# A change to a kernel

A Trainium2 kernel in raw Bass. Each change is traced through the code before it is run; then its result is given, and at the end why.

## The inputs

From the reference program:

~~~python
D_MODEL = 1024
BATCH = 1
SEQ = 256
DEPTH = 2
CHUNK = 64
EPS = 1e-6
ROPE_BASE = 10000.0
RET_HEADS = 4
RET_DIM = 128
RET_VDIM = 128
ATT_HEADS = 8
ATT_DIM = 64
ATT_LEFT_CHUNKS = 8
REL_CLIP = 128
REL_SIZE = CHUNK - 1 + REL_CLIP + 1
SB_HEADS = 16
SB_DIM = 64
SB_BLOCK = 128
N_EXPERTS = 16
N_GROUPS = 4
TOP_K = 2
D_EXPERT = 512
N_EVEN = (DEPTH + 1) // 2
N_ODD = DEPTH // 2
RET_W = RET_HEADS * RET_DIM
RET_VW = RET_HEADS * RET_VDIM
ATT_W = ATT_HEADS * ATT_DIM
EVEN_IN = 2 * RET_W + 2 * RET_VW + 3 * ATT_W
EVEN_MIX = RET_VW + ATT_W
EVEN_SPLITS = (RET_W, 2 * RET_W, 2 * RET_W + RET_VW, 2 * RET_W + 2 * RET_VW,
               2 * RET_W + 2 * RET_VW + ATT_W, 2 * RET_W + 2 * RET_VW + 2 * ATT_W)
SB_W = SB_HEADS * SB_DIM
ODD_IN = 3 * SB_W
HEAD_DIM = 64
ROPE_DIM = HEAD_DIM // 4
ROPE_THETA = 500000.0
Q_BLOCK = 128
FOX_HEADS = D_MODEL // (2 * HEAD_DIM)
NSA_HEADS = D_MODEL // (2 * HEAD_DIM)
NSA_KV_GROUPS = 2
NSA_HPG = NSA_HEADS // NSA_KV_GROUPS
def setup_inputs(seed=0):
    out = dict(first_inputs(seed))
    for name, value in second_inputs(seed + 1).items():
        if name != "x":
            out[name + "_2"] = value
    return out
def setup_inputs(seed=0):
    import zlib
    import numpy as np
    out = dict(_drawn_inputs(seed))
    spreads = {}
    factors = {'att_q_norm_g': 8.0,
     'att_k_norm_g': 3.837,
     'ev_cmp_pos_k_2': 29.431,
     'ev_cmp_pos_v_2': 4.089,
     'od_lambda_2': 8.0,
     'od_subln_g_2': 64.0,
     'att_rel_bias': 3.241}
    for name, (base, spread) in spreads.items():
        noise = np.random.default_rng([zlib.crc32(name.encode()), seed]).standard_normal(out[name].shape)
        drawn = base * np.exp(spread * noise) if base else spread * noise
        out[name] = __import__('jax').numpy.asarray(drawn.astype(out[name].dtype))
    for name, factor in factors.items():
        out[name] = (out[name] * factor).astype(out[name].dtype)
    return out
~~~

## The kernel

This version passes the check below. Parts that the changes do not touch are left out, as marked.

~~~python
import concourse.bass as bass
from concourse import mybir
from contextlib import ExitStack
import numpy as np
F32 = mybir.dt.float32
F32R = mybir.dt.float32r
I32 = mybir.dt.int32
ALU = mybir.AluOpType
ACT = mybir.ActivationFunctionType
AX = mybir.AxisListType
S, D = 256, 1024
TB = S // 128
KD = D // 128
CHUNK = 64
RET_HEADS, RET_DIM = 4, 128
ATT_HEADS = 8
HD = 64
EXPERTS, GROUPS, PER_GROUP, D_EXP = 16, 4, 4, 512
D_FF = 2816
EVEN_IN, ODD_IN, EV_IN, OD_IN = 3584, 3072, 2848, 3072
# ... lines 21 to 23 left out
RING = 3
TILE = 2048
SPLITS = 3
# ... lines 27 to 29 left out
FFN_STEPS = D_FF // FFN_STEP
PASSES = GROUPS
# ... lines 32 to 34 left out
MEM_ORDER = [("k", 0), ("v", 0), ("v", 1), ("k", 1)]
EVEN_ORDER = [0, 1, 4, 5, 2, 6, 3]
PASS_TILES = 6 * PER_GROUP
EV_ORDER = [3, 4, 5, 0, 1, 2]
class Count:
    def __init__(self, sem, at=0):
        self.sem, self.at, self.n = sem, at, 0
    def up(self):
        self.n += 1
        return self.sem, 1
    def now(self):
        return self.sem, self.at + self.n
class Plan:
    def __init__(self):
        self.tiles, self.chunks, self.turns, self.splits = [], [], {}, []
# ... lines 50 to 54 left out
    def tile(self, user="pe", split=True):
# ... lines 56 to 59 left out
            t["order"] = self.pe_tiles
# ... lines 61 to 78 left out
        self.chunks.append(dict(q=len(self.chunks), tile=tile, ready=ready, evac=evac, done=self.evac[evac]))
        return len(self.chunks) - 1
    def turn(self, name, items):
        self.turns[name] = (self.n_turns, items)
        self.n_turns += items
def make_plan():
    p = Plan()
    st = {"ada": [], "mem": []}
# ... lines 87 to 97 left out
    def ada(count):
        for _ in range(count):
            j = len(st["ada"])
            st["ada"].append(p.tiles_of(2, user="sum" if j in SUMMED else "ada"))
# ... lines 102 to 104 left out
    def mem():
        st["mem"].append(p.tile(user="mem"))
# ... lines 107 to 117 left out
    for l in range(2):
        p.turn(f"mem{l}", KD)
    p.turn("a0h1", KD)
    for j in range(7):
        group("even_in", "act")
        ada(ADA_EVEN.count(j))
    ada(ADA_A0)
    for j in range(2):
# ... lines 126 to 132 stand in the diff
        group("odd_in", "act", then=mem if j == 1 else lambda: None)
        ada(1 <= j <= ADA_ODD)
# ... lines 135 to 141 stand in the diff
            st["cmp"] = p.tiles_of(2, split=False)
        group("ev_in", "act", min(512, EV_IN - 512 * j))
    p.turn("b0sparse", 8)
    p.turn("b0forget", 8)
    proj("ev_out", D, "dve")
    mem()
# ... lines 148 to 159 left out
def build(nc, a, out):
    plan, st = make_plan()
    tiles, chunks, turns = plan.tiles, plan.chunks, plan.turns
    ctx = ExitStack()
    with ctx:
# ... lines 165 to 176 left out
        X = sb("x_state", [128, TB, D])
        NB = sb("normed", [128, TB, D])
        PR = sb("projected", [128, TB * EVEN_IN])
        QK = sb("qk_features", [128, 16, S])
        AUX = sb("aux", [128, 3072])
# ... lines 182 to 186 left out
        CS = sb("constants", [128, a["consts"].shape[1]])
        GM = sb("feature_gains", [128, 12, KD])
        MOD = sb("modulation", [128, 2, 48])
        SCL = sb("gain_times_scale", [128, 4, KD])
# ... lines 191 to 195 left out
        RW = sb("router_w", [128, KD, EXPERTS])
        RB = sb("router_b", [128, EXPERTS])
        SCR = sb("scratch", [128, 8, 384])
        ST = sb("small", [128, 320])
        VAR = sb("variance", [128, 32])
        ROOT = sb("root", [128, 32])
        RSD = sb("reciprocal_root", [128, 32])
        SS = sb("square_sums", [128, 8])
        PART = sb("partial_variance", [128, 4])
        EPS_ = sb("epsilon", [128, 1])
# ... lines 206 to 219 left out
        ident, ones = CS[:, 0:128], CS[:, 256:384]
        before = CS[:, 128:256]
        strict = CS[:, 128:512]
        upto = CS[:, 512:640]
        after = CS[:, 640:768]
# ... lines 225 to 236 left out
        bias = AUX[:, :].rearrange("p (h n) -> p h n", h=ATT_HEADS)
        HT = QK[:, 0:8, :]
# ... lines 239 to 247 left out
        B = [PS[:, i, :] for i in range(8)]
# ... lines 249 to 254 left out
        high_ready, split_ready = sem("weights_high_ready"), sem("weights_split")
# ... lines 256 to 260 left out
        copied = {"act": sem("chunk_taken_by_act"), "dve": sem("chunk_taken_by_dve")}
        ada_used, ada_copied, ada_summed = sem("ada_weights_used"), sem("ada_strips_copied"), sem("ada_summed")
        mem_used, mem_taken = sem("mem_weights_used"), sem("mem_keys_values_taken")
        mod_ready = sem("mod_in_psum")
        mod_taken = sem("mod_taken")
        c_loaded = sem("c_and_a_chunk_loaded")
        turned = sem("transposed")
        turn_taken = [sem("transposed_taken_by_act"), sem("transposed_taken_by_dve")]
# ... lines 269 to 273 left out
        squares = sem("squares_summed")
        var_ready, root_ready, normed = sem("variance_ready"), sem("root_ready"), sem("normed")
        x_ready, consts_made = sem("x_ready"), sem("constants_made")
# ... lines 277 to 296 left out
        scales_ready, gains_loaded, b1_mixed = sem("scales_ready"), sem("gains_loaded"), sem("b1_mixed")
        ask_act, told_act = sem("asked_of_act"), sem("done_by_act")
        plan_ready = sem("routing_ready")
        router_ready = sem("router_products")
# ... lines 301 to 305 left out
        NAMES = ["silu", "hidden", "turned", "turned_high", "turned_split", "y_high", "y_taken", "scattered", "multiplied", "added",
                 "used"]
        moe = {n: sem("moe_" + n) for n in NAMES[:-1]}
# ... lines 309 to 323 left out
        rows_high, rows_by_vector = sem("token_rows_high"), sem("token_rows_by_vector")
        PRR, SCRR, AUXR, NBR = [rounded(name, n) for name, n in (("projected", 5632), ("scratch", 3072), ("aux", 3072),
# ... lines 326 to 328 left out
        NH = [SCRR[:, 2048:3072], AUXR[:, 2048:3072]]
        NL = [NBR[:, tb * D:(tb + 1) * D] for tb in range(TB)]
        CHOSEN = PRR[:, 4096:4352].rearrange("p (t n) -> p t n", t=TB)
        SEL = CHOSEN.bitcast(F32)
# ... lines 333 to 338 stand in the diff
        FUS = [PR[:, 1536 + 256 * i:1792 + 256 * i] for i in range(2)]
        HHL = PARTS[:, 0:4096].rearrange("p (i k n) -> p k i n", i=2, k=KD)
        FHH, FHL = PARTS[:, 4096:4608], PARTS[:, 4608:5120]
        def slot(n):
            return W[:, n % RING, :]
# ... lines 344 to 352 left out
            s = tiles[n]["split"]
            return [ap.rearrange("p (k n) -> p k n", k=k) for ap in (high(s), low(s))]
        HIGH_AHEAD, LOW_AHEAD = {"a0": (4, 5), "b0": ()}, {"a0": (4, 6), "b0": ()}
        PASS_ORDER = [("g", 0), ("u", 0), ("g", 1), ("u", 1), ("d", 0), ("g", 2), ("u", 2), ("d", 1),
# ... lines 357 to 476 left out
        def _(eng):
# ... lines 478 to 490 left out
            def load(n, src):
                for i in range(2):
                    free(n, i)
                    load_half(n, i, src)
# ... lines 495 to 498 left out
            def ada(count=1):
# ... lines 500 to 509 left out
                eng.wait_ge(weights_used, tiles[plan.splits[s]]["order"] + 1)
# ... lines 511 to 513 left out
            def mem():
                kind, l = MEM_ORDER[loaded_mems[0]]
                load(st["mem"][loaded_mems[0]], a[{"k": "ca_wk_2", "v": "ca_wv_2"}[kind]][l])
                loaded_mems[0] += 1
            def stream(name, w):
                for j, (ts, _) in enumerate(st[name]):
                    group(ts, w[j])
            mats = {"g": "exp_w_gate", "u": "exp_w_up", "d": "exp_w_down"}
            def expert_source(l, kind, group, e, half):
                w = a[mats[kind]][l].rearrange("(g e) i x p n -> g e i x p n", e=PER_GROUP)
                return w[group, e, half]
            def experts(l):
                base = st[f"moe{l}"]
                first_split = tiles[base]["split"]
                for n in range(base - RING, base):
                    if "split" in tiles[n]:
                        eng.wait_ge(split_ready, 2 * tiles[n]["split"] + 2)
                    else:
                        eng.wait_ge({"ada": ada_used, "mem": mem_used}[tiles[n]["user"]], tiles[n]["order"] + 1)
                with eng.Fori(0, PASSES) as g:
                    for i, (kind, e) in enumerate(PASS_ORDER):
                        for half in range(2):
                            n = base + 2 * i + half
                            src = expert_source(l, kind, g, e, half)
                            for x in range(2):
                                eng.wait_ge(split_ready, 2 * (first_split + 2 * i + half - RING) + x + 1 + g * 2 * PASS_TILES)
                                load_half(n, x, src)
            def overflow(l):
                base = st[f"moe{l}"]
                eng.wait_ge(plan_ready, 2 * l + 1)
                over = eng.value_load(FLAG[0:1, 0:1], min_val=0, max_val=1)
                group = eng.value_load(FLAG[0:1, 1:2], min_val=0, max_val=GROUPS - 1)
                with eng.If(over == 1):
                    eng.wait_ge(split_ready, 2 * (tiles[base + PASSES * PASS_TILES + SPLITS - 1]["split"] + 1))
                    for i, (kind, e) in enumerate(PASS_ORDER):
                        for half in range(2):
                            n = 2 * i + half
                            if n >= RING:
                                eng.wait_ge(ovf[l]["used"], n - RING + 1)
# ... lines 553 to 556 left out
            def feed_forward(l):
                base = st[f"ffn{l}"]
# ... lines 559 to 563 left out
                first_split = tiles[base]["split"]
                if tiles[base - 1]["user"] == "mem":
                    eng.wait_ge(mem_used, tiles[base - 1]["order"] + 1)
                with eng.Fori(0, (FFN_STEPS - 1) // 2) as it:
                    for j in range(6):
                        n = base + 2 + j
                        src = source(j % 3, it * 2 + 1 + j // 3)
# ... lines 571 to 627 left out
        def _(eng):
# ... lines 629 to 636 left out
                eng.wait_ge(split_ready, 2 * (tiles[n]["split"] + 1))
# ... lines 638 to 652 left out
            def stay_busy(bank, count):
                for _ in range(count):
                    eng.matmul(B[bank][:, :], FILL[:, :], FILL[:, :].unsqueeze(1).to_broadcast([128, 4, 128]),
                               start=True, stop=True, skip_group_check=True)
            def turn(name, source, busy=()):
                first, items = turns[name]
                for i in range(items):
                    x = first + i
                    if i >= 4 and busy:
                        stay_busy(4, busy[i - 4])
                    if x >= 4:
                        eng.wait_ge(turn_taken[x % 2], (x - 4) // 2 + 1)
                    for tb in range(TB):
                        mm = eng.transpose(B[x % 4][:, tb * 128:(tb + 1) * 128], source(i, tb), ident)
                    mm.then_inc(*trn.up())
            def turns_taken(name):
                first, items = turns[name]
                for e in range(2):
                    eng.wait_ge(turn_taken[e], (first + items) // 2)
# ... lines 672 to 719 left out
                              (high(tiles[t]["split"])[:, 0:4 * n], low(tiles[t]["split"])[:, 0:4 * n])]
# ... lines 721 to 730 left out
            def project(name, width=lambda j: 512, between=lambda j: None, fresh=None, halfway=lambda j: None):
                for j, (ts, qs) in enumerate(st[name]):
                    group(ts, qs, width(j), None if j else fresh, lambda: halfway(j))
                    between(j)
            def ada_part(j, i, bank):
                if j in IN_SPLITS:
                    n = IN_SPLITS.index(j)
                    if i == 0:
                        eng.wait_ge(chunk_loaded[n], 16 + 32)
                    w = (IN_HIGH, IN_LOW)[i][:, (len(st["even_in"]) * 2 - 3 + n) % SPLITS, :]
                else:
                    t = st["ada"][j][i]
                    loaded(t)
                    w = slot(t)
                w = w.rearrange("p (k n) -> p k n", k=4)
                for k in range(4):
                    mm = eng.matmul(B[bank][32 * k:32 * (k + 1), :], CF[:, 4 * i + k:4 * i + k + 1].to_broadcast([128, 32]),
                                    w[:, k, :], start=i == 0, stop=i == 1, skip_group_check=True)
                mm.then_inc(ada_used, 1)
            def ada_parts(j, bank):
                for i in range(2):
                    ada_part(j, i, bank)
            def modulate(j, bank, after=0, at=0):
                acc, bank = ACC[j % 2], B[bank]
                if j in SUMMED:
                    column = ones[:, 0:1]
                    eng.wait_ge(ada_summed, 2 * (tiles[st["ada"][j][1]]["order"] + 1))
                else:
                    column = one_in_32
                    eng.wait_ge(ada_copied, STRIPS.index(j) + 1)
                if after:
                    eng.wait_ge(mod_taken, after)
                if (j % 12) // 2 in (2, 5):
                    mm = eng.matmul(bank[:, :], column.to_broadcast([128, 128]), acc, start=True, stop=True)
                else:
                    for i in range(4):
                        mm = eng.matmul(bank[:, at + i:at + i + 1], acc[:, i * 128:(i + 1) * 128], column,
                                        start=True, stop=True)
                mm.then_inc(mod_ready, 1)
# ... lines 770 to 785 left out
            def turn_normed(name, busy=()):
                normed_n[0] += 1
                eng.wait_ge(normed, normed_n[0])
                turn(name, lambda i, tb: NB[:, tb, i * 128:(i + 1) * 128], busy)
# ... lines 790 to 978 left out
            def scatter(m, taken, sources):
                for c in range(4):
                    h, tb = c // 2, c % 2
                    backs = [BACK[:, back * S + tb * 128:back * S + (tb + 1) * 128] for back, _ in sources]
                    for i, (_, y) in enumerate(sources):
                        eng.matmul(B[4 + c][:, :], backs[i], YH[:, y * D + h * 512:y * D + (h + 1) * 512],
                                   start=i == 0, stop=False)
                    if c == 0:
                        eng.wait_ge(m["y_taken"], taken)
                    for i, (_, y) in enumerate(sources):
# ... lines 989 to 1001 stand in the diff
                eng.matmul(B[7][:, 4:8], ones, hot[:, 0, :], start=True, stop=False)
                eng.matmul(B[7][:, 4:8], before, hot[:, 1, :], start=False, stop=True)
                eng.matmul(B[7][:, 8:12], ones, hot[:, 0, :], start=True, stop=False)
                eng.matmul(B[7][:, 8:12], ones, hot[:, 1, :], start=False, stop=True).then_inc(router_ready, 1)
# ... lines 1006 to 1013 stand in the diff
                combine_weights()
                stay_busy(0, 6)
                eng.wait_ge(mod_taken, 16 + 8 * l)
                first_split = tiles[base]["split"]
                with eng.Fori(0, PASSES) as p:
                    def wait_tile(i):
                        eng.wait_ge(split_ready, p * 2 * PASS_TILES + 2 * (first_split + i + 1))
                        return high(first_split + i), low(first_split + i)
                    experts_pass(moe, p + PASSES * l, p + 5 * l, wait_tile, False)
# ... lines 1023 to 1118 left out
                            mm.then_inc(feature_turned, 2)
                    features_wait(RET_HEADS)
# ... lines 1121 to 1134 stand in the diff
            turn_normed("a1h1", (2, 2, 2, 2))
            def in_odd(j):
                if 2 <= j:
                    modulate(14 + j, 2 + j % 2, 13 + j)
# ... lines 1139 to 1142 left out
            eng.wait_ge(mod_taken, 20)
            P1 = pview(ODD_IN)
            eng.wait_ge(copied["act"], chunks[st["odd_in"][-1][1][-1]]["done"])
# ... lines 1146 to 1148 left out
            def stick_scores(t):
# ... lines 1150 to 1152 left out
                for to, keys, asks in ((slice(0, 256), slice(0, 128), slice(0, 256)),
                                       (slice(256, 384), slice(128, 256), slice(128, 256))):
                    for e in range(2):
                        rows = slice(HD * e, HD * (e + 1))
# ... lines 1157 to 1160 left out
            for t in range(STICKS + 2):
# ... lines 1162 to 1173 left out
                if t >= 2:
# ... lines 1175 to 1180 left out
                    for e in range(2):
                        h, rows = 2 * (t - 2) + e, slice(HD * e, HD * (e + 1))
                        v = [P1[:, jb, 2048 + HD * h:2048 + HD * (h + 1)] for jb in range(TB)]
                        eng.matmul(B[6][rows, 0:256], v[0], A[:, e, 0:256], start=True, stop=False)
                        mm = eng.matmul(B[6][rows, 128:256], v[1], A[:, e, 256:384], start=False, stop=True)
                    mm.then_inc(stick_valued, 1)
                if t in (2, 4, 6, 8):
                    modulate(19 + t // 2, 7, 19 + t // 2)
# ... lines 1189 to 1198 stand in the diff
            HC = ST[:, 0:60]
            def sparse_source(i, tb):
# ... lines 1201 to 1297 left out
                s0, f0 = tiles[base]["split"], FFN_STEPS * l
# ... lines 1299 to 1364 left out
        def _(eng):
# ... lines 1366 to 1375 left out
            def splits(end):
                while at_split[0] < end:
                    s = at_split[0]
                    at_split[0] += 1
                    t = tiles[plan.splits[s]]
                    for i in range(2):
                        eng.wait_ge(w_loaded[t["slot"]][i], t["loaded"])
                        if s >= SPLITS and i == 0:
                            eng.wait_ge(weights_used, tiles[plan.splits[s - SPLITS]]["order"] + 1)
                        eng.activation(half_of(high(s), i, t["size"]), half_of(slot(t["n"]), i, t["size"]), ACT.Copy)\
                           .then_inc(high_ready, 1)
# ... lines 1387 to 1391 left out
            def take_turned(name, dst, affine=None, split=False):
                first, items = turns[name]
                for i in range(items):
                    x = first + i
                    if x % 2 == 0:
                        eng.wait_ge(turned, x + 1)
                        if affine is None or affine(i) is None:
                            ins = eng.activation(dst(i), B[x % 4][:, 0:S], ACT.Copy)
                        else:
                            g, s = affine(i)
                            if s is None:
                                ins = eng.activation(dst(i), B[x % 4][:, 0:S], ACT.Copy, scale=g)
                            else:
                                ins = eng.activation(dst(i), B[x % 4][:, 0:S], ACT.Identity, scale=g, bias=s)
                        ins.then_inc(turn_taken[0], 1)
                    if split and i % 2 == 1:
                        high_features(i - 1, 2, (x + 1) // 2)
# ... lines 1409 to 1423 left out
                    last = min(end, tiles[ts[1]]["split"] + 3)
# ... lines 1425 to 1428 left out
            sq, warmed = [0], [0]
            def warm(function):
                warmed[0] += 1
                eng.activation(WARM[:, warmed[0] - 1:warmed[0]], EPS_[:, :], function)
            def square(dst, src, at):
                sq[0] += 1
                eng.activation(dst, src, ACT.Square, accum_out=SS[:, at:at + 1]).then_inc(squares, 1)
# ... lines 1436 to 1442 left out
            def norm_x(n):
                warm(ACT.Sqrt)
                for tb in range(TB):
                    if n:
                        eng.wait_ge(x_ready, 2 * n - 1 + tb)
                    elif tb == 0:
                        eng.wait_ge(x_loaded, 16)
                    square(NB[:, tb, :], X[:, tb, :], tb)
                    if n:
                        eng.wait_ge(squares, sq[0])
                        eng.activation(ROOT[:, tb:tb + 1], SS[:, tb:tb + 1], ACT.Sqrt, scale=1.0 / D, bias=EPS_[:, :])\
                           .then_inc(root_ready, 1)
# ... lines 1455 to 1460 stand in the diff
                eng.wait_ge(squares, sq[0])
                eng.activation(ROOT[:, to:to + 1], SS[:, sums:sums + 1], ACT.Sqrt, scale=1.0 / D,
                               bias=PART[:, part:part + 1]).then_inc(root_ready, 1)
            def norm_rows(places):
                seen = set()
                for i, (bank, h, tb, ready) in enumerate(places):
# ... lines 1467 to 1487 left out
            def norm_project(name, done):
                qs = [(q, j, tb) for j, (_, pair_) in enumerate(st[name]) for tb, q in enumerate(pair_)]
                warm(ACT.Sqrt)
                for j, (ts, _) in enumerate(st[name]):
                    splits(tiles[ts[1]]["split"] + 3)
                norm_rows(chunk_places(qs))
                norm_new_x(done)
            def await_ask():
                asked[0] += 1
                eng.wait_ge(ask_act, asked[0])
# ... lines 1498 to 1568 left out
            def experts_pass(m, P, G, l, y, used_at, high_at, exact):
# ... lines 1570 to 1615 left out
                eng.wait_ge(m["used"], used_at(2 * PLACE["d", 3] + 1))
                for h in range(2):
# ... lines 1618 to 1636 stand in the diff
                        for x in range(2):
                            eng.wait_ge(w_loaded[t["slot"]][x], t["loaded"] + p * (16 * PASS_TILES // RING))
                            if x == 0:
                                eng.wait_ge(weights_used, p * PASS_TILES + (t["order"] - SPLITS + 1))
                            eng.activation(half_of(high(t["split"]), x), half_of(slot(t["n"]), x), ACT.Copy)\
# ... lines 1642 to 1648 left out
            def feature(i):
                return HT[:, i, :]
            def copy_ada(j, bank):
                eng.wait_ge(ada_used, 2 * (STRIPS.index(j) + 1))
                eng.activation(ACC[j % 2], B[bank][:, :], ACT.Copy).then_inc(ada_copied, 1)
            def take_mem(m, halves):
                kind, l = MEM_ORDER[m]
# ... lines 1656 to 1679 left out
            end = tiles[st["even_in"][-1][0][1]]["split"] + 1
# ... lines 1681 to 1686 left out
                last = min(end, tiles[ts[1]]["split"] + 3)
# ... lines 1688 to 1711 left out
            def in_a0(t):
# ... lines 1713 to 1718 left out
                if t <= 3:
                    copy_ada(10 + t, 6)
                if t == 3:
                    eng.wait_ge(ada_used, 2 * (STRIPS.index(IN_SPLITS[-1]) + 1))
            copy_ada(9, 6)
            attention(Pairs("a0", P0), HIGH_AHEAD["a0"], in_a0)
# ... lines 1725 to 1737 stand in the diff
            take_project("odd_in", lambda j, tb: P1[:, tb, j * 512:(j + 1) * 512],
                         tiles[st["odd_in"][-1][0][1]]["split"] + 1)
            take_turned("a1qk", lambda i: QK[:, i, :], lambda i: (HD ** -0.5, None) if i < 8 else None)
            eng.preload_act_table_set("natural_log_exp_and_others")
            for t in range(STICKS + 3):
                if t < STICKS:
                    eng.wait_ge(stick_scored, t + 1)
                    g = stick_logs_at(t)
                    eng.activation(g, stick_banks(t), ACT.Abs).then_inc(*done.up())
                    eng.wait_ge(*done.now())
                    eng.activation(g, g, ACT.Exp, scale=-1.0).then_inc(*done.up())
                    eng.wait_ge(*done.now())
                    eng.activation(g, g, ACT.Ln, bias=1.0).then_inc(stick_log, 1)
# ... lines 1751 to 1755 left out
                if 2 <= t < STICKS + 2:
                    eng.wait_ge(stick_valued, t - 1)
                    eng.activation(HH[:, t - 2, :], B[6][:, 0:S], ACT.Copy).then_inc(stick_high, 1)
# ... lines 1759 to 1767 stand in the diff
            P2 = pview(EV_IN)
            first_split = tiles[st["ev_in"][0][0][0]]["split"]
            for j, (ts, qs) in enumerate(st["ev_in"]):
                lo = 512 * EV_ORDER[j]
                splits(first_split + (4, 6, 8, 10, 11, 12)[j])
                if j == 4:
                    eng.wait_ge(gates_summed, 1)
                    eng.activation(CT, B[2][:, 0:S], ACT.Copy).then_inc(gates_copied, 1)
# ... lines 1776 to 1797 left out
            for e in range(2):
                rows = slice(HD * e, HD * (e + 1))
# ... lines 1800 to 1810 left out
                s = tiles[st[f"caq{l}"][0]]["split"]
# ... lines 1812 to 1820 left out
            def feed_forward(l):
# ... lines 1822 to 1824 left out
                splits(tiles[st[f"caq{l}"][0]]["split"] + 5)
                base, f0 = tiles[st[f"ffn{l}"]], FFN_STEPS * l
# ... lines 1827 to 1859 left out
                end = tiles[st[f"ffn{l}"] + 3 * FFN_STEPS - 1]["order"] + 1
# ... lines 1861 to 1885 left out
        def _(eng):
# ... lines 1887 to 1889 left out
            def settle():
                eng.wait_ge(*vec.now())
# ... lines 1892 to 1894 left out
            def wide(ap, *shape):
                return ap.to_broadcast(list(shape))
# ... lines 1897 to 1900 left out
            def splits(end):
                while at_split[0] < end:
                    s = at_split[0]
                    at_split[0] += 1
                    n = plan.splits[s]
                    for i in range(2):
                        eng.wait_ge(high_ready, 2 * s + i + 1)
                        low_half(s, n, i, tiles[n]["size"])
# ... lines 1909 to 1912 left out
            def take_turned(name, dst, affine=None, split=False):
# ... lines 1914 to 1937 left out
            def normalise(src):
# ... lines 1939 to 1942 left out
                ins.then_inc(normed, 1)
            def norm_x():
                sqn[0] += TB
                for tb in range(TB):
                    roots[0] += 1
                    eng.wait_ge(root_ready, roots[0])
                    eng.reciprocal(RSD[:, tb:tb + 1], ROOT[:, tb:tb + 1]).then_inc(*vec.up())
# ... lines 1950 to 1963 stand in the diff
                        tmp = PR[:, (q % 4) * 512:(q % 4 + 1) * 512]
                        V(tmp, B[4 + q % 4][:, :], GB[:, gate, j * 512:(j + 1) * 512], ALU.mult).then_inc(copied["dve"], 1)
# ... lines 1966 to 1971 stand in the diff
            taken = copied["dve"]
            def low_parts(count, gain=None, first=0):
# ... lines 1974 to 1990 left out
            def add_normed(gain, places, done, new=True):
                seen = set()
                for i, (bank, h, tb) in enumerate(places):
# ... lines 1994 to 1997 left out
                    to = slice(h * 512, (h + 1) * 512)
                    V(NB[:, tb, to], B[bank][:, :], GB[:, gain, to], ALU.mult).then_inc(taken, 1)
                    if tb in seen:
# ... lines 2001 to 2005 left out
                        for x in range(2):
                            to = slice(x * 512, (x + 1) * 512)
# ... lines 2008 to 2026 left out
                splits(tiles[st[name][1][0][1]]["split"] + 3)
# ... lines 2028 to 2119 left out
            def copy_ada(j, bank):
                eng.wait_ge(ada_used, 2 * (STRIPS.index(j) + 1))
                eng.tensor_copy(ACC[j % 2], B[bank][:, :]).then_inc(ada_copied, 1)
# ... lines 2123 to 2128 left out
                    acc, t = ACC[j % 2], tiles[st["ada"][j][k // 4]]
# ... lines 2130 to 2144 left out
            def ada_take(j, bank, at=0):
                l, i = j // 12, j % 12
                if i == 4:
                    eng.wait_ge(gates_loaded, 16 * (l + 1))
                eng.wait_ge(mod_ready, j + 1)
                bank, to = B[bank], MOD[:, l, 4 * i:4 * i + 4]
                ada_taken[0] += 1
                if i // 2 in (2, 5):
                    g = GB[:, int(i // 2 == 5), (i % 2) * 512:(i % 2 + 1) * 512]
                    V(g, bank[:, :], g, ALU.add).then_inc(mod_taken, 1)
                else:
                    V(to, bank[:, at:at + 4], ABF[:, l, 4 * i:4 * i + 4], ALU.add).then_inc(mod_taken, 1)
                if i in (3, 9):
                    n = 2 * l + i // 6
                    eng.wait_ge(mod_taken, ada_taken[0])
                    at = 8 + 24 * (i // 6)
                    eng.scalar_tensor_tensor(out=SCL[:, n, :], in0=MOD[:, l, at:at + 8], scalar=1.0, in1=GM[:, n, :],
                                             op0=ALU.add, op1=ALU.mult).then_inc(scales_ready, 1)
            def route(l):
# ... lines 2164 to 2193 left out
                V(hot, mark, wide(gid.unsqueeze(2), 128, TB, GROUPS), ALU.is_equal).then_inc(groups_chosen, 1)
                base, rest = ST[:, 232:234], ST[:, 234:236]
                eng.tensor_scalar(base, gid, 8.0, float(SLOTS), ALU.add, ALU.mult).then_inc(*vec.up())
                settle()
                eng.tensor_scalar(rest, base, -1.0, float(SLOTS * (GROUPS - 1)), ALU.mult, ALU.add).then_inc(*vec.up())
                G = [SCR[:, tb, 0:64].rearrange("p (g j i) -> p g j i", g=4, j=4) for tb in range(TB)]
                E = [SCR[:, 2 + tb, 0:64].rearrange("p (g j i) -> p g j i", g=4, j=4) for tb in range(TB)]
                other = [wide(v4(sel)[:, tb].unsqueeze(2), 128, 4, 4, 4) for tb in range(TB)]
# ... lines 2202 to 2209 stand in the diff
                eng.tensor_reduce(pos, rk, AX.X, ALU.add).then_inc(*vec.up())
                settle()
                late, slot_in = ST[:, 230:232], ST[:, 236:238]
                eng.scalar_tensor_tensor(out=late, in0=pos, scalar=float(SLOTS), in1=rest, op0=ALU.is_ge, op1=ALU.mult)\
                   .then_inc(*vec.up())
                V(slot_in, pos, base, ALU.add).then_inc(*vec.up())
# ... lines 2216 to 2325 left out
            def add_scattered(m, l, n0):
                for c in range(4):
# ... lines 2328 to 2332 left out
                    eng.wait_ge(m["multiplied"], n)
                    xs = X[:, tb, h * 512:(h + 1) * 512]
# ... lines 2335 to 2352 stand in the diff
                        t = tiles[first["n"] + i]
                        for x in range(2):
                            eng.wait_ge(high_ready, p * 2 * PASS_TILES + (2 * t["split"] + x + 1))
                            low_half(t["split"], t["n"], x)
                    experts_pass(moe, p + PASSES * l, p + 5 * l, p,
                                 lambda i: p * PASS_TILES + (first["order"] + i + 1), low_at, False)
# ... lines 2359 to 2365 left out
            def feature(i):
# ... lines 2367 to 2389 left out
            def in_even(j):
# ... lines 2391 to 2404 left out
                if j == 3:
                    eng.wait_ge(a0_squared, 4)
                    for x in range(2):
                        for tb in range(TB):
                            to = 16 * tb + 8 * x
# ... lines 2410 to 2428 left out
            def in_a0(t):
# ... lines 2430 to 2439 left out
                if t == 1:
                    for i in range(2):
                        parts[0] += 2
                        eng.wait_ge(features_high, parts[0])
                        hl, hh = [ap[:, 2 * i:2 * i + 2, :].rearrange("p k n -> p (k n)") for ap in (HL, HH)]
                        V(hl, B[2 + i][:, :], hh.bitcast(F32), ALU.subtract).then_inc(features_split, 2)
# ... lines 2446 to 2455 stand in the diff
            def in_odd(j):
                if j >= 2:
                    ada_take(14 + j, 2 + j % 2)
            eng.tensor_scalar(minus_upto, before, 1.0, None, ALU.subtract).then_inc(*vec.up())
            eng.tensor_scalar(minus_ones, ones, -1.0, None, ALU.mult).then_inc(*vec.up())
            eng.tensor_copy(stick_ident, ident).then_inc(*vec.up())
            eng.tensor_scalar(stick_mask, strict, 1.0, 2.0 ** 100, ALU.subtract, ALU.mult).then_inc(*vec.up())
# ... lines 2463 to 2467 left out
            for t in range(STICKS + 3):
# ... lines 2469 to 2474 left out
                if 2 <= t < STICKS + 2:
                    eng.wait_ge(stick_high, t - 1)
                    V(HL[:, t - 2, :], B[6][:, 0:S], HH[:, t - 2, :].bitcast(F32), ALU.subtract).then_inc(stick_split, 1)
                if t < STICKS:
                    ada_steps(2)
                if t in (2, 4, 6, 8):
# ... lines 2481 to 2489 stand in the diff
            P2 = pview(EV_IN)
            ANG, N_, CSB = SCR[:, 0, 0:32], SCR[:, 0, 32:64], SCR[:, 4, 0:32]
# ... lines 2492 to 2646 left out
                s = tiles[st[f"caq{l}"][0]]["split"]
# ... lines 2648 to 2654 left out
                splits(tiles[st[f"caq{l}"][0]]["split"] + 5)
# ... lines 2656 to 2823 left out
    lead, (rows, columns) = w.shape[:-2], w.shape[-2:]
    blocks, steps = columns // width, rows // (256 * tiles)
    w = w.reshape(lead + (tiles, 2, steps, 128, blocks, width))
    at = len(lead)
    order = tuple(range(at)) + tuple(at + i for i in (4, 0, 1, 3, 2, 5))
# ... lines 2829 to 2851 left out
    rows = [g("norm1_g")[0], g("norm2_g")[0], g("norm1_g")[1], g("norm2_g")[1]]
# ... lines 2853 to 2863 left out
    at = np.clip(np.arange(S)[:, None] - np.arange(S)[None, :], -(CHUNK - 1), 128) + CHUNK - 1
# ... lines 2865 to 2881 left out
~~~

## The check

Each version is built for the chip and then run in the instruction-level simulator with its race detector on. The run must end, and the outputs must be finite and agree with the reference within bounds. A version can fail by a data race, a semaphore race, a deadlock, NaN or inf, wrong values, a read of memory that it has not written, or a refusal by the build. The simulator fills memory that was never written with NaN and refuses most reads of bytes that still belong to an earlier tile.

## Change 1, to the kernel above

~~~diff
--- before.py
+++ after.py
@@ -126,7 +126,7 @@
         ada(j)
         group("even_out", "dve")
     ada(ADA_OUT - 1)
-    p.turn("a0h2", KD)
+    p.turn("a0raw", 4)
     experts(0)
     p.turn("a1h1", KD)
     for j in range(6):
@@ -135,7 +135,7 @@
     p.turn("a1qk", 16)
     ada(ADA_A1)
     proj("odd_out", D, "dve")
-    p.turn("a1h2", KD)
+    p.turn("a1raw", 4)
     experts(1)
     for j in EV_ORDER:
         if j == EV_ORDER[-1]:
@@ -333,6 +333,8 @@
         SLOT_ROWS = PR[:, 5640:6664]
         BACK = PRR[:, 4352:5632]
         WSL = PR[:, 5632:5636]
+        RWG = PR[:, 6664:6792].rearrange("p (k n) -> p k n", k=KD)
+        ROUTER_SHIFT = PR[:, 6792:6808]
         FSG = [PR[:, 256 * i:256 * (i + 1)] for i in range(2)]
         FHE = PR[:, 512:1024]
         FGS = [PR[:, 1024 + 256 * i:1280 + 256 * i] for i in range(2)]
@@ -989,13 +991,36 @@
                         mm = eng.matmul(B[4 + c][:, :], backs[i], YL[h][:, y * 512:(y + 1) * 512],
                                         start=False, stop=i == len(sources) - 1)
                     mm.then_inc(m["scattered"], 1)
+            def shift_products(l):
+                for k in range(KD):
+                    mm = eng.matmul(B[2][:, 0:EXPERTS], MOD[:, l, 24 + k:25 + k].to_broadcast([128, 128]), RW[:, k, :],
+                                    start=k == 0, stop=k == KD - 1)
+            def turn_raw(tb, first, rows):
+                eng.wait_ge(x_ready, rows)
+                for h in range(2):
+                    for k in range(4):
+                        at = (4 * h + k) * 128
+                        mm = eng.transpose(B[first + h][:, k * 128:(k + 1) * 128], X[:, tb, at:at + 128], ident)
+                    mm.then_inc(*trn.up())
             def route(l):
-                for tb in range(TB):
+                eng.wait_ge(scales_ready, 3 * l + 3)
+                normed_n[0] += TB
+                turn_raw(0, 2, 4 * l + 1)
+                if l == 0:
+                    ada_part(15, 0, 5)
+                    eng.wait_ge(mod_taken, 15)
+                turn_raw(1, 0, 4 * l + 2)
+                seen = turns[f"a{l}raw"][0] // 2
+                for tb, taken in enumerate(turn_taken):
                     for k in range(KD):
-                        mm = eng.matmul(B[6][:, tb * 16:(tb + 1) * 16], HT[:, k, tb * 128:(tb + 1) * 128], RW[:, k, :],
+                        if k % 4 == 0:
+                            eng.wait_ge(taken, seen + k // 4 + 1)
+                        mm = eng.matmul(B[6][:, tb * 16:(tb + 1) * 16], HT[:, k, tb * 128:(tb + 1) * 128], RWG[:, k, :],
                                         start=(k == 0), stop=(k == KD - 1))
-                mm.then_inc(router_ready, 1)
-                stay_busy(0, 5)
+                    mm.then_inc(router_ready, 1)
+                if l == 0:
+                    ada_part(15, 1, 5)
+                stay_busy(0, 0 if l == 0 else 5)
                 hot = ST[:, 256:264].rearrange("p (t g) -> p t g", t=TB)
                 eng.wait_ge(groups_chosen, l + 1)
                 eng.matmul(B[7][:, 0:4], before, hot[:, 0, :], start=True, stop=True)
@@ -1006,8 +1031,10 @@
             def experts(l):
                 route(l)
                 base = st[f"moe{l}"]
-                stay_busy(0, 8)
-                eng.wait_ge(rows_by_vector, 5 * l + 1)
+                if l == 0:
+                    modulate(15, 7, at=260)
+                stay_busy(0, 2 if l == 0 else 4)
+                eng.wait_ge(rows_by_vector, 6 * l + 2)
                 gather(5 * l)
                 turn_rows(5 * l)
                 eng.wait_ge(plan_ready, 2 * l + 2)
@@ -1121,14 +1148,13 @@
             attention(Pairs("a0", P0), in_a0)
             eng.wait_ge(mod_taken, 13)
             eng.wait_ge(out_split, PAIR_OUTS["a0"])
-            eo = [q for _, qs in st["even_out"] for q in qs]
-            project("even_out", halfway=lambda j: modulate(14, 1, at=4) if j else ada_parts(14, 0))
-            eng.wait_ge(copied["dve"], chunks[eo[1]]["done"])
-            ada_parts(15, 6)
-            eng.wait_ge(mod_taken, 15)
-            turn_normed("a0h2")
-            turns_taken("a0h2")
-            modulate(15, 7, at=260)
+            def within_out(j):
+                if j == 0:
+                    ada_parts(14, 0)
+                    shift_products(0)
+                else:
+                    modulate(14, 1, at=4)
+            project("even_out", halfway=within_out)
             experts(0)
             eng.wait_ge(moe["multiplied"], 2)
             mem_steps(16, [half_of(B[5], i, 512) for i in range(2)])
@@ -1189,10 +1215,7 @@
             stay_busy(0, 11)
             eng.wait_ge(mod_taken, 24)
             eng.wait_ge(stick_split, STICKS)
-            project("odd_out")
-            stay_busy(0, 13)
-            turn_normed("a1h2")
-            turns_taken("a1h2")
+            project("odd_out", halfway=lambda j: None if j else shift_products(1))
             experts(1)
             P2 = pview(EV_IN)
             LF = ST[:, 0:256].rearrange("p (t n) -> p t n", t=TB)
@@ -1455,6 +1478,19 @@
                 if not n:
                     eng.wait_ge(squares, sq[0])
                     take_root(SS, TB, D)
+            def norm_and_take_raw(l):
+                warm(ACT.Sqrt)
+                for tb in range(TB):
+                    eng.wait_ge(x_ready, 4 * l + 1 + tb)
+                    square(NB[:, tb, :], X[:, tb, :], tb)
+                    eng.wait_ge(squares, sq[0])
+                    eng.activation(ROOT[:, tb:tb + 1], SS[:, tb:tb + 1], ACT.Sqrt, scale=1.0 / D, bias=EPS_[:, :])\
+                       .then_inc(root_ready, 1)
+                    if tb == 0:
+                        for h in range(2):
+                            eng.wait_ge(turned, turns[f"a{l}raw"][0] + h + 1)
+                            eng.activation(HT[:, 4 * h:4 * h + 4, 0:128], B[2 + h].rearrange("p (k n) -> p k n", k=4), ACT.Copy)\
+                               .then_inc(turn_taken[0], 1)
             def root_of(sums, part, to):
                 roots[0] += 1
                 eng.wait_ge(var_ready, roots[0])
@@ -1618,19 +1654,24 @@
                     ins = eng.activation(YH[:, bass.ds(y * D + h * 512, 512)], B[h][:, :], ACT.Copy)
                 ins.then_inc(m["y_high"], 1)
             def experts(l):
+                first = tiles[st[f"moe{l}"]]
                 for tb in range(TB):
-                    ins = eng.activation(NH[tb], NB[:, tb, :], ACT.Copy)
-                ins.then_inc(rows_high, 1)
-                first = tiles[st[f"moe{l}"]]
-                splits(first["split"] + SPLITS)
-                eng.wait_ge(router_ready, 2 * l + 1)
-                eng.activation(ST[:, 0:32], B[6][:, 0:32], ACT.Sigmoid).then_inc(*told.up())
+                    eng.wait_ge(normed, 3 * l + tb + 3)
+                    eng.activation(NH[tb], NB[:, tb, :], ACT.Copy).then_inc(rows_high, 1)
+                    if tb == 0:
+                        warm(ACT.Sigmoid)
+                await_ask()
+                eng.activation(ST[:, 0:32], ST[:, 0:32], ACT.Sigmoid).then_inc(*told.up())
+                if l == 0:
+                    copy_ada(15, 5)
+                splits(first["split"] + 2)
                 take_rows(5 * l)
                 take_gathered(5 * l, l, 0)
                 eng.wait_ge(xg_taken, 36 * l + 4)
                 high_gathered(0)
-                eng.wait_ge(rows_by_vector, 5 * l + 5)
+                eng.wait_ge(rows_by_vector, 6 * l + 6)
                 high_gathered(1)
+                splits(first["split"] + SPLITS)
                 with eng.Fori(0, PASSES) as p:
                     def high_at(i):
                         t = tiles[first["n"] + i]
@@ -1725,13 +1766,11 @@
             splits(tiles[st["even_out"][-1][0][1]]["split"])
             copy_ada(14, 0)
             take_project("even_out", None, tiles[st["even_out"][-1][0][1]]["split"] + 1)
-            norm_x(1)
-            copy_ada(15, 6)
-            eng.wait_ge(scales_ready, 2)
-            take_turned("a0h2", feature, lambda i: (SCL[:, 1, i:i + 1], MOD[:, 0, 24 + i:25 + i]))
+            splits(tiles[st["moe0"]]["split"] + 1)
+            norm_and_take_raw(0)
             experts(0)
             norm_x(2)
-            eng.wait_ge(scales_ready, 3)
+            eng.wait_ge(scales_ready, 4)
             take_turned("a1h1", feature, lambda i: (SCL[:, 2, i:i + 1], MOD[:, 1, i:i + 1]), True)
             take_mem(0, B[5].rearrange("p (a n) -> p a n", a=2))
             P1 = pview(ODD_IN)
@@ -1759,9 +1798,7 @@
                 if t >= STICKS:
                     splits(at_split[0] + 1)
             take_project("odd_out", None)
-            norm_x(3)
-            eng.wait_ge(scales_ready, 4)
-            take_turned("a1h2", feature, lambda i: (SCL[:, 3, i:i + 1], MOD[:, 1, 24 + i:25 + i]))
+            norm_and_take_raw(1)
             experts(1)
             norm_whole_x(8)
             take_features(KD, lambda k: GM[:, 4, k:k + 1])
@@ -1950,14 +1987,42 @@
                     settle()
                     ins = eng.tensor_scalar(NB[:, tb, :], X[:, tb, :], RSD[:, tb:tb + 1], None, ALU.mult)
                 ins.then_inc(normed, 1)
+            def norm_and_take_raw(l):
+                sqn[0] += TB
+                for tb in range(TB):
+                    roots[0] += 1
+                    eng.wait_ge(root_ready, roots[0])
+                    eng.reciprocal(RSD[:, tb:tb + 1], ROOT[:, tb:tb + 1]).then_inc(*vec.up())
+                    settle()
+                    eng.tensor_scalar(NB[:, tb, :], X[:, tb, :], RSD[:, tb:tb + 1], None, ALU.mult).then_inc(normed, 1)
+                    if tb == 0:
+                        for h in range(2):
+                            eng.wait_ge(turned, turns[f"a{l}raw"][0] + h + 3)
+                            eng.tensor_copy(HT[:, 4 * h:4 * h + 4, 128:256], B[h].rearrange("p (k n) -> p k n", k=4))\
+                               .then_inc(turn_taken[1], 1)
+            def fold_gains(l):
+                eng.wait_ge(scales_ready, 3 * l + 2)
+                V(RWG, RW[:, :, :], wide(SCL[:, 2 * l + 1, :].unsqueeze(2), 128, KD, EXPERTS), ALU.mult).then_inc(*vec.up())
+                eng.tensor_copy(ROUTER_SHIFT, B[2][:, 0:EXPERTS]).then_inc(scales_ready, 1)
+            def take_logits(l):
+                for tb in range(TB):
+                    eng.wait_ge(router_ready, 3 * l + tb + 1)
+                    to = slice(tb * EXPERTS, (tb + 1) * EXPERTS)
+                    ins = eng.scalar_tensor_tensor(out=ST[:, to], in0=B[6][:, to], scalar=RSD[:, tb:tb + 1],
+                                                   in1=ROUTER_SHIFT, op0=ALU.mult, op1=ALU.add)
+                ins.then_inc(ask_act, 1)
+            def low_rows(l, tb):
+                eng.wait_ge(rows_high, 2 * l + tb + 1)
+                V(NL[tb], NB[:, tb, :], NH[tb].bitcast(F32), ALU.subtract).then_inc(rows_by_vector, 1)
             def project(name, end=len(plan.splits), between=lambda j: None, before=lambda j: None):
                 for j, (ts, _) in enumerate(st[name]):
                     before(j)
                     splits(min(end, tiles[ts[1]]["split"] + 3))
                     between(j)
-            def add_projected(name, gate, end=len(plan.splits)):
+            def add_projected(name, gate, end=len(plan.splits), ahead=lambda j: None, behind=lambda j: None):
                 for j, (ts, qs) in enumerate(st[name]):
                     splits(min(end, tiles[ts[1]]["split"] + 3))
+                    ahead(j)
                     for tb, q in enumerate(qs):
                         c = chunks[q]
                         eng.wait_ge(by_name[c["ready"][0]], c["ready"][1])
@@ -1966,6 +2031,7 @@
                         eng.wait_ge(copied["dve"], c["done"])
                         xs = X[:, tb, j * 512:(j + 1) * 512]
                         V(xs, xs, tmp, ALU.add).then_inc(*((x_ready, 1) if j == 1 else vec.up()))
+                    behind(j)
             def finish_x():
                 for tb in range(TB):
                     eng.memset(FINI[:, tb:tb + 1], 0.0).then_inc(x_ready, 1)
@@ -2202,8 +2268,9 @@
                 own = [wide(v4(sel)[:, tb].unsqueeze(3), 128, 4, 4, 4) for tb in range(TB)]
                 for tb in range(TB):
                     V(E[tb], other[tb], own[tb], ALU.is_equal).then_inc(*vec.up())
+                low_rows(l, 1)
                 eng.wait_ge(groups_chosen, l + 1)
-                eng.wait_ge(router_ready, 2 * l + 2)
+                eng.wait_ge(router_ready, 3 * l + 3)
                 rk, pos = ST[:, 204:212].rearrange("p (t g) -> p t g", t=TB), ST[:, 212:214]
                 V(rk, B[7][:, 0:8].rearrange("p (t g) -> p t g", t=TB), hot, ALU.mult).then_inc(*vec.up())
                 settle()
@@ -2335,18 +2402,16 @@
                     V(xs, xs, TMP[c % 2], ALU.add).then_inc(m["added"], 1)
                 eng.wait_ge(m["added"], n0 + 4)
             def experts(l):
-                eng.wait_ge(rows_high, l + 1)
-                for tb in range(TB):
-                    ins = V(NL[tb], NB[:, tb, :], NH[tb].bitcast(F32), ALU.subtract)
-                ins.then_inc(rows_by_vector, 1)
                 first = tiles[st[f"moe{l}"]]
-                splits(first["split"] + SPLITS)
+                low_rows(l, 0)
+                take_logits(l)
+                route(l)
                 if l == 0:
                     ada_take(15, 7, 260)
-                route(l)
                 take_gathered(5 * l, l, 1)
                 low_gathered(5 * l)
                 copy_back(5 * l, 0)
+                splits(first["split"] + SPLITS)
                 eng.wait_ge(backs_copied, 5 * l + 1)
                 with eng.Fori(0, PASSES) as p:
                     def low_at(i):
@@ -2446,10 +2511,13 @@
                 if t <= 5:
                     ada_take(8 + t, 7 if t <= 4 else 1)
             attention(Pairs("a0", P0), LOW_AHEAD["a0"], in_a0)
-            add_projected("even_out", 0, tiles[st["even_out"][-1][0][1]]["split"] + 1)
-            ada_take(14, 1, 4)
-            norm_x()
-            take_turned("a0h2", feature, lambda i: (SCL[:, 1, i:i + 1], MOD[:, 0, 24 + i:25 + i]))
+            def in_even_out(j):
+                if j:
+                    ada_take(14, 1, 4)
+                    splits(tiles[st["moe0"]]["split"] + 1)
+            add_projected("even_out", 0, tiles[st["even_out"][-1][0][1]]["split"] + 1, in_even_out,
+                          lambda j: None if j else fold_gains(0))
+            norm_and_take_raw(0)
             experts(0)
             norm_x()
             take_turned("a1h1", feature, lambda i: (SCL[:, 2, i:i + 1], MOD[:, 1, i:i + 1]), True)
@@ -2481,9 +2549,8 @@
                     ada_take(19 + t // 2, 7)
                 if t >= STICKS:
                     splits(at_split[0] + 1)
-            add_projected("odd_out", 0)
-            norm_x()
-            take_turned("a1h2", feature, lambda i: (SCL[:, 3, i:i + 1], MOD[:, 1, 24 + i:25 + i]))
+            add_projected("odd_out", 0, behind=lambda j: None if j else fold_gains(1))
+            norm_and_take_raw(1)
             experts(1)
             norm_whole_x()
             low_parts(KD, lambda k: GM[:, 4, k:k + 1])
~~~

### Trace

1. Hunks in order.
- Plan: `a0h2` and `a1h2` (KD = 8 items) become `a0raw` and `a1raw` (4 items).
- Views: `RWG` is PR 6664:6792 and `ROUTER_SHIFT` is PR 6792:6808.
- PE: `shift_products` (B[2]), `turn_raw` (B[2], B[3], then B[0], B[1]), and `route` with three `router_ready` increments and `ada_part(15, …, 5)`.
- PE `experts`: `modulate(15, 7, at=260)`, and `rows_by_vector` waited at 6l+2.
- PE `even_out` and `odd_out`: shift products at the halfway point; the old normed turns are removed.
- ACT: `norm_and_take_raw`; `experts` reordered; `splits(moe0 + 1)` before the norm; `scales_ready` waited at 4.
- DVE: `norm_and_take_raw`, `fold_gains`, `take_logits`, `low_rows`; `add_projected` gains `ahead` and `behind`; `experts` reordered; `in_even_out` adds `ada_take(14, 1, 4)` and `splits(moe0 + 1)`.

2. Turn counts. `turn_raw` raises `trn` twice for each tb, so four times for four items. ACT raises `turn_taken[0]` twice and DVE raises `turn_taken[1]` twice, which keeps `(first + items) // 2` true for later turns. PE waits `seen + k // 4 + 1`, so seen+1 for k = 0..3 and seen+2 for k = 4..7. ACT waits `turned` at first+1 and first+2; DVE waits at first+3 and first+4. This agrees.

3. `scales_ready`. `ada_take` raises it at j = 3, 9, 15, 21, and `fold_gains` raises it twice. The order is j=3:1, j=9:2, fold(0):3, j=15:4, j=21:5, fold(1):6. The waits `3 * l + 2` (2, 5), `3 * l + 3` (3, 6) and the new 4 for `a1h1` all fit.

4. Are B[2] and `ROUTER_SHIFT` written before they are read? `shift_products(0)` runs in the first group's halfway hook, and `fold_gains(0)` runs in `behind(0)`, after DVE waited for both chunks of that group. The body of PE's `group` is left out, but the hook's name puts it before the group's last matmuls, and the Trainium skill's TensorE page says matmuls complete in program order. `turn_raw(0, 2, …)` overwrites B[2] only after `scales_ready` 3. MOD columns 24..31 come from j = 6 and 7 (18 and 19 for l = 1), covered by `mod_taken` 13 and 24. The operands are legal: one PSUM input to each DVE instruction.

5. Counts in routing. `router_ready` rises three times per layer, with waits 3l+1, 3l+2 and 3l+3. `rows_high` rises twice, with waits 2l+1 and 2l+2. `rows_by_vector` was 5 per layer and is now 6, with waits 6l+2 and 6l+6. ACT waits `normed` at 3l+tb+3, which needs two earlier increments before the first raw norm; `normalise` carries such an increment, but its calls are left out. Two such calls give 3,4 for layer 0, 5 for `a1h1` and 6,7 for layer 1, which fits.

6. Is `ada_part(15, 0, 5)` safe on B[5]? `even_in` makes 7 groups of two chunks, q = 0..13, so `even_out` has q = 14..17 and `B[4 + q % 4]` gives B[6], B[7], B[4], B[5]. B[5] therefore holds the last chunk (j = 1, tb = 1). PE has waited only for `x_ready` 1, raised by j = 1, tb = 0, while DVE's next instruction is `V(tmp, B[5], …)`. `mod_taken` 15 is waited after `ada_part` and concerns an earlier DVE instruction. If no chunk is made in the left-out plan lines, nothing orders these two accesses. This is a possible PSUM race, if the point is reached.

7. Is it reached? The early splits decide that. DVE, at j = 1, runs `ahead(j)` before its chunk loop:
`splits(tiles[st["moe0"]]["split"] + 1)`.
With s equal to the split of the first expert tile, this waits `eng.wait_ge(high_ready, 2 * s + i + 1)`. ACT raises that in its own new `splits(tiles[st["moe0"]]["split"] + 1)`, placed before `norm_and_take_raw(0)`, after `eng.wait_ge(w_loaded[t["slot"]][i], t["loaded"])`. So both engines need the first expert tile to have been loaded.

8. Who loads that tile, and when? The DMA engine's `experts(l)` loads every expert tile inside `with eng.Fori(0, PASSES)`, and before the loop runs:
`for n in range(base - RING, base)` with RING = 3, waiting `ada_used` at `tiles[n]["order"] + 1` for a tile without a split.
Which tiles are base-3..base-1? The plan calls `ada(ADA_OUT - 1)` last, then a turn (no tiles), then `experts(0)`. In the `even_out` loop `ada(j)` makes one strip, at j = 1.

9. Is strip 15 that last one? `in_odd` modulates 14+j for j from 2, so 16 first, and `ada(1 <= j <= ADA_ODD)` supplies one strip per group from j = 1; those are 16 onward. Strip 14 is used in `even_out`, matching `ada(j)` at j = 1. Strip 15 thus comes from `ada(ADA_OUT - 1)`, and its two tiles are base-2 and base-1. They go through `ada_part`, which raises `ada_used`, so their user is "ada". The prior code agrees: it used `ada_parts(15, 6)` after the projection and split layer 0's expert tiles only inside `experts`.

10. When does PE raise `ada_used` for strip 15? In the new `route(0)`: first `turn_raw(0, 2, 1)`, which waits `x_ready` >= 1; then `ada_part(15, 0, 5)`; then `turn_raw(1, …)`, waiting `x_ready` >= 2; then router matmuls waiting on both `turn_taken`; and only then `ada_part(15, 1, 5)`. Formerly PE ran both parts after a wait for `chunks[eo[1]]`, that is, chunks of j = 0, which needed no `x_ready`.

11. Close the loop. `x_ready` 1 is raised in DVE's j = 1 chunk loop, after `ahead(1)`. The chain is: DVE in `splits(moe0 + 1)` waits for ACT's high half; ACT waits for the expert tile's load; the DMA engine waits for `ada_used` of both strip-15 tiles; PE waits for `x_ready` 1; DVE has not reached that add. Could an earlier load meet `w_loaded`? The `loaded` target is that tile's own, and its only printed load is inside the Fori.

12. A second cycle stands without DVE's call. ACT blocks in its early `splits` before `norm_and_take_raw(0)`, while `ada_part(15, 1, 5)` needs `turn_taken[0]` from that very function. Layer 1 has no such call: `odd_out` passes only `behind`.

13. Correction to step 6: PE never passes `x_ready` 1, so the B[5] overlap is not met. The `route`, `low_rows` and `take_logits` changes are not reached either.

14. Ranking: the wait cycle of steps 7 to 11 is certain on every schedule and comes at the second `even_out` group; the B[5] race lies behind it. The residual doubt is the left-out tile order between strip 15 and the first expert tile. The forecast is a deadlock in layer 0's output projection.

Verdict before the run: it deadlocks (chance of passing: 6 in 100).

### Result

The version deadlocked.

~~~text
DeadlockException: Deadlock detected!
simulate(): machine quiescent with 33 timeline(s) still parked — deadlock:
  core 0 I-10517: parked on SemWait { wait: SyncWait { sync_type: semaphore, id: 106, ant_name: Some("weights_high_ready"), wait_mode: sem_ge_imm, wait_value: Some(37), wait_reg: None }, receive_overhead_ns: 7 }
  core 0 I-13414: parked on SemWait { wait: SyncWait { sync_type: semaphore, id: 139, ant_name: Some("x_ready"), wait_mode: sem_ge_imm, wait_value: Some(4), wait_reg: None }, receive_overhead_ns: 8 }
  core 0 I-239: parked on SemWait { wait: SyncWait { sync_type: semaphore, id: 116, ant_name: Some("ada_weights_used"), wait_mode: sem_ge_imm, wait_value: Some(23), wait_reg: None }, receive_overhead_ns: 0 }
[cut]
~~~

## Trying a fix

Steps 7 to 12 found this. `weights_high_ready` 37 is the vector engine's 2 * 18 + 1 for split 18, the first expert tile; `ada_weights_used` 23 is likely the loader's wait for strip 15's first tile. Both early `splits` calls must go. Step 6's unordered reuse of B[5] is mended too.

~~~diff
--- before.py
+++ after.py
@@ -1008,5 +1008,5 @@
                 turn_raw(0, 2, 4 * l + 1)
                 if l == 0:
-                    ada_part(15, 0, 5)
+                    ada_part(15, 0, 4)
                     eng.wait_ge(mod_taken, 15)
                 turn_raw(1, 0, 4 * l + 2)
@@ -1020,5 +1020,5 @@
                     mm.then_inc(router_ready, 1)
                 if l == 0:
-                    ada_part(15, 1, 5)
+                    ada_part(15, 1, 4)
                 stay_busy(0, 0 if l == 0 else 5)
                 hot = ST[:, 256:264].rearrange("p (t g) -> p t g", t=TB)
@@ -1664,5 +1664,5 @@
                 eng.activation(ST[:, 0:32], ST[:, 0:32], ACT.Sigmoid).then_inc(*told.up())
                 if l == 0:
-                    copy_ada(15, 5)
+                    copy_ada(15, 4)
                 splits(first["split"] + 2)
                 take_rows(5 * l)
@@ -1767,5 +1767,4 @@
             copy_ada(14, 0)
             take_project("even_out", None, tiles[st["even_out"][-1][0][1]]["split"] + 1)
-            splits(tiles[st["moe0"]]["split"] + 1)
             norm_and_take_raw(0)
             experts(0)
@@ -2515,5 +2514,4 @@
                 if j:
                     ada_take(14, 1, 4)
-                    splits(tiles[st["moe0"]]["split"] + 1)
             add_projected("even_out", 0, tiles[st["even_out"][-1][0][1]]["split"] + 1, in_even_out,
                           lambda j: None if j else fold_gains(0))
~~~

Neither engine now asks for an expert tile before `x_ready` and the raw turns, so strip 15 can be used and its slots freed; `experts` still makes the splits. B[4] holds chunk 16, whose read precedes `x_ready` 1, and `modulate(15, ...)` waits for the copy. The risk is in code never reached before: the `normed` base, the ask and told counts, and B[6] and B[7] shared by two engines at different columns. Chance of passing: 70 in 100.

The patched version failed with a data race.

~~~text
PsumBankConflict: PSUM bank conflict (core 0): DVE READ(banks) and the earlier PE WRITE(banks) both use PSUM bank 6, partitions 0-31, and nothing orders them: the earlier instruction is PE instruction #776 and engine DVE is only synchronized with PE instructions through #768. Two engines may not access one 2048-byte PSUM bank within the same 32-partition quadrant at the same time, reads included and whether or not their bytes overlap (here partitions 0-127 on PE and 0-127 on DVE): the bank is one single-ported RAM per partition and the hardware does not arbitrate. On trn2 the NEFF runs to completion and NRT reports TRAINIUM_NC_ERROR_TYPE_PSUM_COLLISION (NRT_EXEC_COMPLETED_WITH_ERR, code 1004), a colliding read can return corrupted data and a colliding Activation or DVE write is mostly dropped; measured for every pairing of a PE write, an Activation read or write and a DVE read or write in one block, clean across quadrants and across banks. Order the two with a semaphore wait, or put them on different banks. (neuron-cc's scheduler fences such pairs, in a pass concourse does not run; T
~~~

### A second try, on top of the first

The deadlock is gone; a fault it hid now shows. `route` computes the two token halves' logits in bank 6, KD = 8 matmuls each. `take_logits` waits `3 * l + tb + 1`, so at tb = 0 the vector engine knows PE only through #768 and reads while the second half, ending at #776, may be writing. Disjoint columns do not help. The read must wait for `3 * l + 2`. The same slip is printed for bank 7: the change put `modulate(15, 7, at=260)` after the routing matmuls, where it may meet the read of `B[7][:, 0:8]`, and `ada_take` after `route`. As before the change, both go before `groups_chosen` is raised, since PE's routing matmuls wait on it; ACT's copy of the strip needs the logits and both of PE's `ada_part(15, ...)` products, which come before PE's wait on `groups_chosen`, so no cycle arises.

~~~diff
--- before.py
+++ after.py
@@ -1021,4 +1021,5 @@
                 if l == 0:
                     ada_part(15, 1, 4)
+                    modulate(15, 7, at=260)
                 stay_busy(0, 0 if l == 0 else 5)
                 hot = ST[:, 256:264].rearrange("p (t g) -> p t g", t=TB)
@@ -1032,6 +1033,4 @@
                 route(l)
                 base = st[f"moe{l}"]
-                if l == 0:
-                    modulate(15, 7, at=260)
                 stay_busy(0, 2 if l == 0 else 4)
                 eng.wait_ge(rows_by_vector, 6 * l + 2)
@@ -2006,5 +2005,5 @@
             def take_logits(l):
                 for tb in range(TB):
-                    eng.wait_ge(router_ready, 3 * l + tb + 1)
+                    eng.wait_ge(router_ready, 3 * l + 2)
                     to = slice(tb * EXPERTS, (tb + 1) * EXPERTS)
                     ins = eng.scalar_tensor_tensor(out=ST[:, to], in0=B[6][:, to], scalar=RSD[:, tb:tb + 1],
@@ -2405,7 +2404,7 @@
                 low_rows(l, 0)
                 take_logits(l)
-                route(l)
                 if l == 0:
                     ada_take(15, 7, 260)
+                route(l)
                 take_gathered(5 * l, l, 1)
                 low_gathered(5 * l)
~~~

Both logit halves are finished before bank 6 is read, and bank 7 passes from PE to the vector engine and back through `mod_ready` and `groups_chosen`. ACT answers the ask and copies strip 15 before either engine needs more, so no wait cycle is added; `scales_ready` keeps its order. What remains is left-out code after routing, its bank use and the told count, and layer 1, none of which has yet been run. Chance of passing: 72 in 100.

The patched version passed the check.

The check passes, so both faults are cured; the patched version was not run on a chip. It gives up layer 0's early split of the first expert tile, and in both layers taking the first half's logits beside the second half's matmuls. "Both early `splits` calls must go" is too strong: using strip 15 before any `x_ready` wait could also serve. The B[4] and bank 7 edits were not tested alone. The loader's tile was a guess at left-out lines.

## Why change 1 failed

The deciding rule comes from the code: an engine cannot pass its wait, and a preload that waits for all three previous tiles cannot precede any one's use. In the kernel before the change, the same waits were harmless because strip 15 was used before any expert tile was split. A chip would hang too: semaphore waits form the cycle.

The second fault has its rule in the Trainium skill's PSUM page: two engines may not access one bank in the same quadrant at once, even at different columns. Before the change a single increment after both halves' matmuls released the read of the logits. A chip would raise a collision error there if the accesses met, and the read could return wrong data.

The trace in hindsight. Steps 7 to 11 decided the deadlock and hold. One sentence of step 13 is too broad: by step 10 PE does enter the changed `route(0)` and stops at the `x_ready` wait of its first `turn_raw`; only what follows there is not reached. The first message's waits support the tile order of step 9, the doubt that step 14 left to omitted plan lines. Step 12's second cycle through ACT holds by the code, not run alone.

Step 5 matched the counts of `router_ready` but did not ask which bank PE still writes when the first count releases the read; that hid the bank 6 fault. No step compared the moved `modulate(15, 7, at=260)` with the routing read of bank 7 either. Its `normed` base rested on left-out calls, and the passing run agrees with it. Step 6's B[5] overlap was never reached and stays not run; it also rests on chunk numbers partly from omitted lines. The patched version avoids it with B[4], by the same numbering a chunk already taken at `x_ready` 1.

To carry over. When a change makes an engine wait earlier for a prefetched tile, list what the loading queue waits for before that load, and check that none of it needs work the waiting engine has yet to do. When it splits one increment into several, check that each released read shares no PSUM bank and quadrant with another engine's access that nothing orders against it.
